# Residual adds of the three post-norms shared out between the Vector and Pool engines, and the sum of squares before the second block moved to the tensor engine

A Trainium2 kernel in raw Bass, reviewed for correctness before it was run.

## The reference

~~~python
import jax, jax.numpy as jnp
from jax import lax
import numpy as np
D_MODEL = 1024
BATCH = 1
SEQ = 512
DEPTH = 1
MIX_WIDTH = D_MODEL
CONV_WIDTH = MIX_WIDTH // 2
CONV_GROUPS = 8
CONV_K = 3
MLSTM_HEADS = 4
MLSTM_V_DIM = (MIX_WIDTH - CONV_WIDTH) // MLSTM_HEADS
MLSTM_QK_DIM = MLSTM_V_DIM // 2
CHUNK = 128
D_FF = 2816
FFN_RESIDUAL_SCALE = 0.5
EPS = 1e-6
NEG_INF = -1e30
IN_SIZES = (CONV_WIDTH, CONV_WIDTH, CONV_WIDTH,
            MLSTM_HEADS * MLSTM_QK_DIM, MLSTM_HEADS * MLSTM_QK_DIM,
            MLSTM_HEADS * MLSTM_V_DIM, MLSTM_HEADS * MLSTM_V_DIM,
            2 * MLSTM_HEADS, 2 * MLSTM_HEADS)
W_IN_COLS = sum(IN_SIZES)
def rmsnorm(x, g):
    x32 = x.astype(jnp.float32)
    y = x32 * lax.rsqrt(jnp.mean(x32 * x32, axis=-1, keepdims=True) + EPS)
    return (y * g.astype(jnp.float32)).astype(x.dtype)
def swiglu(x, w_in, w_out):
    gate, up = jnp.split(x @ w_in, 2, axis=-1)
    return (jax.nn.silu(gate) * up) @ w_out
def mlstm_chunkwise(q, k, v, li, lf):
    B, H, S, DK = q.shape
    DV = v.shape[-1]
    NC = S // CHUNK
    q = q.reshape(B, H, NC, CHUNK, DK)
    k = k.reshape(B, H, NC, CHUNK, DK)
    v = v.reshape(B, H, NC, CHUNK, DV)
    li = li.reshape(B, H, NC, CHUNK)
    lf = lf.reshape(B, H, NC, CHUNK)
    b = jnp.cumsum(lf, axis=-1)
    g = b[..., -1]
    causal = jnp.tril(jnp.ones((CHUNK, CHUNK), dtype=bool))
    D = jnp.where(causal, b[..., :, None] - b[..., None, :] + li[..., None, :], NEG_INF)
    m_intra = jnp.max(D, axis=-1)
    w = g[..., None] - b + li
    m_chunk = jnp.max(w, axis=-1)
    e = jnp.exp(w - m_chunk[..., None])
    C_chunk = jnp.einsum('bhcl,bhclk,bhclv->bhckv', e, k, v)
    n_chunk = jnp.einsum('bhcl,bhclk->bhck', e, k)
    def step(carry, inp):
        C, n, m = carry
        g_c, Cc, nc, mc = inp
        m_new = jnp.maximum(g_c + m, mc)
        a = jnp.exp(g_c + m - m_new)
        s = jnp.exp(mc - m_new)
        C_new = a[..., None, None] * C + s[..., None, None] * Cc
        n_new = a[..., None] * n + s[..., None] * nc
        return (C_new, n_new, m_new), (C, n, m)
    init = (jnp.zeros((B, H, DK, DV), jnp.float32),
            jnp.zeros((B, H, DK), jnp.float32),
            jnp.full((B, H), NEG_INF, jnp.float32))
    xs = (jnp.moveaxis(g, 2, 0), jnp.moveaxis(C_chunk, 2, 0),
          jnp.moveaxis(n_chunk, 2, 0), jnp.moveaxis(m_chunk, 2, 0))
    _, (C_prev, n_prev, m_prev) = lax.scan(step, init, xs)
    C_prev = jnp.moveaxis(C_prev, 0, 2)
    n_prev = jnp.moveaxis(n_prev, 0, 2)
    m_prev = jnp.moveaxis(m_prev, 0, 2)
    m_inter = b + m_prev[..., None]
    m_t = jnp.maximum(m_inter, m_intra)
    P = jnp.exp(D - m_t[..., None]) * jnp.einsum('bhctk,bhcsk->bhcts', q, k)
    inter = jnp.exp(m_inter - m_t)
    numer = inter[..., None] * jnp.einsum('bhctk,bhckv->bhctv', q, C_prev) \
        + jnp.einsum('bhcts,bhcsv->bhctv', P, v)
    denom = inter * jnp.einsum('bhctk,bhck->bhct', q, n_prev) + jnp.sum(P, axis=-1)
    h = numer / jnp.maximum(jnp.abs(denom), jnp.exp(-m_t))[..., None]
    return h.reshape(B, H, S, DV)
def mixer(xn, w_in, conv_w, conv_b, gate_i_bias, gate_f_bias, head_gain, w_out):
    Bsz, S, _ = xn.shape
    H, DK, DV = MLSTM_HEADS, MLSTM_QK_DIM, MLSTM_V_DIM
    split_points = [int(p) for p in np.cumsum(IN_SIZES)[:-1]]
    bg, cg, hc, q, k, v, o, ig, fg = jnp.split(xn @ w_in, split_points, axis=-1)
    u = cg * hc
    u = lax.conv_general_dilated(u, conv_w[:, None, :].astype(u.dtype), window_strides=(1,),
                                 padding=[(1, 1)], dimension_numbers=('NWC', 'WIO', 'NWC'),
                                 feature_group_count=CONV_WIDTH)
    y_conv = bg * (u + conv_b.astype(u.dtype))
    def heads(t, d):
        return t.reshape(Bsz, S, H, d).transpose(0, 2, 1, 3).astype(jnp.float32)
    qh = heads(q, DK) * (DK ** -0.5)
    kh = heads(k, DK)
    vh = heads(v, DV)
    li = (ig.astype(jnp.float32) + gate_i_bias.astype(jnp.float32)).reshape(Bsz, S, 2, H).transpose(2, 0, 3, 1)
    lf = jax.nn.log_sigmoid(fg.astype(jnp.float32) + gate_f_bias.astype(jnp.float32)).reshape(Bsz, S, 2, H).transpose(2, 0, 3, 1)
    h_fwd = mlstm_chunkwise(qh, kh, vh, li[0], lf[0])
    flip = lambda t: jnp.flip(t, axis=2)
    h_bwd = flip(mlstm_chunkwise(flip(qh), flip(kh), flip(vh), flip(li[1]), flip(lf[1])))
    h = h_fwd + h_bwd
    h = h * lax.rsqrt(jnp.mean(h * h, axis=-1, keepdims=True) + EPS) \
        * head_gain.astype(jnp.float32).reshape(H, 1, DV)
    h = h.transpose(0, 2, 1, 3).reshape(Bsz, S, H * DV).astype(xn.dtype)
    y_mlstm = jax.nn.sigmoid(o) * h
    return jnp.concatenate([y_conv, y_mlstm], axis=-1) @ w_out
def first_inputs(seed: int = 0) -> dict:
    key = jax.random.key(seed)
    ks = jax.random.split(key, 20)
    H = MLSTM_HEADS
    def nrm(k, shape, scale):
        return jax.random.normal(k, shape, jnp.float32) * scale
    def gain(k, n):
        return 1.0 + 0.05 * jax.random.normal(k, (DEPTH, n), jnp.float32)
    f_bias = jnp.tile(jnp.linspace(3.0, 6.0, H, dtype=jnp.float32), 2)[None, :] + nrm(ks[12], (DEPTH, 2 * H), 0.1)
    return {
        'x': jax.random.normal(ks[0], (BATCH, SEQ, D_MODEL), jnp.float32),
        'norm_ffn1_pre': gain(ks[1], D_MODEL),
        'norm_ffn1_post': gain(ks[2], D_MODEL),
        'w_ffn1_in': nrm(ks[3], (DEPTH, D_MODEL, 2 * D_FF), D_MODEL ** -0.5),
        'w_ffn1_out': nrm(ks[4], (DEPTH, D_FF, D_MODEL), D_FF ** -0.5),
        'norm_mix_pre': gain(ks[5], D_MODEL),
        'norm_mix_post': gain(ks[6], D_MODEL),
        'w_mix_in': nrm(ks[7], (DEPTH, D_MODEL, W_IN_COLS), D_MODEL ** -0.5),
        'conv_w': nrm(ks[8], (DEPTH, CONV_K, CONV_WIDTH), CONV_K ** -0.5),
        'conv_b': nrm(ks[9], (DEPTH, CONV_WIDTH), 0.02),
        'gate_i_bias': nrm(ks[10], (DEPTH, 2 * H), 0.1),
        'gate_f_bias': f_bias,
        'mlstm_norm': gain(ks[11], H * MLSTM_V_DIM),
        'w_mix_out': nrm(ks[13], (DEPTH, MIX_WIDTH, D_MODEL), MIX_WIDTH ** -0.5),
        'norm_ffn2_pre': gain(ks[14], D_MODEL),
        'norm_ffn2_post': gain(ks[15], D_MODEL),
        'w_ffn2_in': nrm(ks[16], (DEPTH, D_MODEL, 2 * D_FF), D_MODEL ** -0.5),
        'w_ffn2_out': nrm(ks[17], (DEPTH, D_FF, D_MODEL), D_FF ** -0.5),
    }
def first_block(x, norm_ffn1_pre, norm_ffn1_post, w_ffn1_in, w_ffn1_out,
              norm_mix_pre, norm_mix_post, w_mix_in, conv_w, conv_b,
              gate_i_bias, gate_f_bias, mlstm_norm, w_mix_out,
              norm_ffn2_pre, norm_ffn2_post, w_ffn2_in, w_ffn2_out):
    for l in range(DEPTH):
        h = swiglu(rmsnorm(x, norm_ffn1_pre[l]), w_ffn1_in[l], w_ffn1_out[l])
        x = x + FFN_RESIDUAL_SCALE * rmsnorm(h, norm_ffn1_post[l])
        h = mixer(rmsnorm(x, norm_mix_pre[l]), w_mix_in[l], conv_w[l], conv_b[l],
                  gate_i_bias[l], gate_f_bias[l], mlstm_norm[l], w_mix_out[l])
        x = x + rmsnorm(h, norm_mix_post[l])
        h = swiglu(rmsnorm(x, norm_ffn2_pre[l]), w_ffn2_in[l], w_ffn2_out[l])
        x = x + FFN_RESIDUAL_SCALE * rmsnorm(h, norm_ffn2_post[l])
    return x
N_HEADS = 16
HEAD_DIM = D_MODEL // N_HEADS
D_ATTN = N_HEADS * HEAD_DIM
BLOCK_Q = 128
SB_SCALE = HEAD_DIM ** -0.5
POOL_WINDOWS = (2, 4, 8, 16)
N_POOL_GROUPS = len(POOL_WINDOWS)
D_POOL = D_MODEL
POOL_GROUP_DIM = D_POOL // N_POOL_GROUPS
SPLITS = (D_ATTN, D_ATTN, D_ATTN, D_ATTN, D_POOL, D_POOL, D_MODEL, D_MODEL)
IN_COLS = sum(SPLITS)
def rms_norm(x, gain):
    xf = x.astype(jnp.float32)
    y = xf * lax.rsqrt(jnp.mean(xf * xf, axis=-1, keepdims=True) + EPS)
    return (y * gain.astype(jnp.float32)).astype(x.dtype)
def stick_breaking_attention(q, k, v):
    S = q.shape[2]
    outs = []
    for i in range(S // BLOCK_Q):
        q0, q1 = i * BLOCK_Q, (i + 1) * BLOCK_Q
        qb = q[:, :, q0:q1]
        kb = k[:, :, :q1]
        vb = v[:, :, :q1]
        z = jnp.einsum('bhqd,bhkd->bhqk', qb, kb).astype(jnp.float32) * SB_SCALE
        q_pos = jnp.arange(q0, q1)[:, None]
        k_pos = jnp.arange(q1)[None, :]
        mask = k_pos < q_pos
        log_1m_beta = jnp.where(mask, -jax.nn.softplus(z), 0.0)
        suffix = lax.cumsum(log_1m_beta, axis=3, reverse=True) - log_1m_beta
        w = jnp.where(mask, jnp.exp(jax.nn.log_sigmoid(z) + suffix), 0.0)
        outs.append(jnp.einsum('bhqk,bhkd->bhqd', w.astype(vb.dtype), vb))
    return jnp.concatenate(outs, axis=2)
def multiscale_causal_pool(u, pool_w, pool_scale):
    B, S, _ = u.shape
    uf = u.astype(jnp.float32)
    pos_count = jnp.arange(S) + 1
    diffs = []
    for g, win in enumerate(POOL_WINDOWS):
        ug = uf[:, :, g * POOL_GROUP_DIM:(g + 1) * POOL_GROUP_DIM]
        cs = jnp.cumsum(ug, axis=1)
        cs_shift = jnp.pad(cs, ((0, 0), (win, 0), (0, 0)))[:, :S]
        count = jnp.minimum(pos_count, win).astype(jnp.float32)[None, :, None]
        diffs.append((cs - cs_shift) / count - ug)
    d = jnp.stack(diffs, axis=2).astype(u.dtype)
    mixed = jnp.einsum('bsgc,gcd->bsgd', d, pool_w).reshape(B, S, D_POOL)
    return mixed * pool_scale
def hybrid_layer(x, c, norm_gain, w_ada, b_ada, w_in, pool_w, pool_scale,
                 w_branch_a, w_branch_b, w_out):
    B, S, D = x.shape
    mod = jax.nn.silu(c) @ w_ada + b_ada
    shift, scale, gate = jnp.split(mod, 3, axis=-1)
    h = rms_norm(x, norm_gain) * (1.0 + scale[:, None, :]) + shift[:, None, :]
    proj = h @ w_in
    offs = np.cumsum(SPLITS)[:-1].tolist()
    q, k, v, z_a, u, z_b, m_a, m_b = jnp.split(proj, offs, axis=-1)
    to_heads = lambda t: t.reshape(B, S, N_HEADS, HEAD_DIM).transpose(0, 2, 1, 3)
    attn = stick_breaking_attention(to_heads(q), to_heads(k), to_heads(v))
    attn = attn.transpose(0, 2, 1, 3).reshape(B, S, D_ATTN)
    p_a = (attn * jax.nn.silu(z_a)) @ w_branch_a
    pooled = multiscale_causal_pool(u, pool_w, pool_scale)
    p_b = (pooled * jax.nn.silu(z_b)) @ w_branch_b
    merged = jax.nn.sigmoid(m_a) * p_a + jax.nn.sigmoid(m_b) * p_b
    out = merged @ w_out
    return x + gate[:, None, :] * out
def second_inputs(seed: int = 0) -> dict:
    key = jax.random.key(seed)
    ks = jax.random.split(key, 13)
    f32 = jnp.float32
    nrm = lambda k, shape, s: jax.random.normal(k, shape, f32) * s
    return {
        "x": nrm(ks[0], (BATCH, SEQ, D_MODEL), 1.0),
        "c": nrm(ks[1], (BATCH, D_MODEL), 1.0),
        "norm_gain": 1.0 + nrm(ks[2], (DEPTH, D_MODEL), 0.05),
        "w_ada": nrm(ks[3], (DEPTH, D_MODEL, 3 * D_MODEL), 0.5 * D_MODEL ** -0.5),
        "b_ada": nrm(ks[4], (DEPTH, 3 * D_MODEL), 0.01),
        "w_in": nrm(ks[5], (DEPTH, D_MODEL, IN_COLS), D_MODEL ** -0.5),
        "pool_w": nrm(ks[6], (DEPTH, N_POOL_GROUPS, POOL_GROUP_DIM, POOL_GROUP_DIM), POOL_GROUP_DIM ** -0.5),
        "pool_scale": 1.0 + nrm(ks[7], (DEPTH, D_POOL), 0.1),
        "w_branch_a": nrm(ks[8], (DEPTH, D_ATTN, D_MODEL), D_ATTN ** -0.5),
        "w_branch_b": nrm(ks[9], (DEPTH, D_POOL, D_MODEL), D_POOL ** -0.5),
        "w_out": nrm(ks[10], (DEPTH, D_MODEL, D_MODEL), D_MODEL ** -0.5),
        "final_gain": 1.0 + nrm(ks[11], (D_MODEL,), 0.05),
    }
def second_block(x, c, norm_gain, w_ada, b_ada, w_in, pool_w, pool_scale,
              w_branch_a, w_branch_b, w_out, final_gain):
    for l in range(DEPTH):
        x = hybrid_layer(x, c, norm_gain[l], w_ada[l], b_ada[l], w_in[l], pool_w[l],
                         pool_scale[l], w_branch_a[l], w_branch_b[l], w_out[l])
    return rms_norm(x, final_gain)
def setup_inputs(seed=0):
    out = dict(first_inputs(seed))
    for name, value in second_inputs(seed + 1).items():
        if name != "x":
            out[name + "_2"] = value
    return out
def reference(
    x, norm_ffn1_pre, norm_ffn1_post, w_ffn1_in, w_ffn1_out, norm_mix_pre, norm_mix_post,
    w_mix_in, conv_w, conv_b, gate_i_bias, gate_f_bias, mlstm_norm, w_mix_out, norm_ffn2_pre,
    norm_ffn2_post, w_ffn2_in, w_ffn2_out, c_2, norm_gain_2, w_ada_2, b_ada_2, w_in_2, pool_w_2,
    pool_scale_2, w_branch_a_2, w_branch_b_2, w_out_2, final_gain_2,
):
    x = first_block(
        x, norm_ffn1_pre, norm_ffn1_post, w_ffn1_in, w_ffn1_out, norm_mix_pre, norm_mix_post,
        w_mix_in, conv_w, conv_b, gate_i_bias, gate_f_bias, mlstm_norm, w_mix_out,
        norm_ffn2_pre, norm_ffn2_post, w_ffn2_in, w_ffn2_out,
    )
    return second_block(
        x, c_2, norm_gain_2, w_ada_2, b_ada_2, w_in_2, pool_w_2, pool_scale_2, w_branch_a_2,
        w_branch_b_2, w_out_2, final_gain_2,
    )
_drawn_inputs = setup_inputs
def setup_inputs(seed=0):
    import zlib
    import numpy as np
    out = dict(_drawn_inputs(seed))
    spreads = {}
    factors = {'conv_b': 4.475,
     'gate_i_bias': 8.0,
     'mlstm_norm': 3.189,
     'norm_ffn2_post': 3.614,
     'norm_gain_2': 8.0,
     'b_ada_2': 8.0,
     'pool_scale_2': 8.0}
    for name, (base, spread) in spreads.items():
        noise = np.random.default_rng([zlib.crc32(name.encode()), seed]).standard_normal(out[name].shape)
        drawn = base * np.exp(spread * noise) if base else spread * noise
        out[name] = __import__('jax').numpy.asarray(drawn.astype(out[name].dtype))
    for name, factor in factors.items():
        out[name] = (out[name] * factor).astype(out[name].dtype)
    return out
~~~

## The kernel before

This version passed the check below.

Parts that the change does not touch are left out, as marked.

~~~python
import concourse.bass as bass
from concourse import mybir
from contextlib import ExitStack
fp32 = mybir.dt.float32
f32r = mybir.dt.float32r
bf16 = mybir.dt.bfloat16
ALU = mybir.AluOpType
ACT = mybir.ActivationFunctionType
AX = mybir.AxisListType
P = 128
T = 512
TB = T // P
D = 1024
KD = D // P
FF = 2816
KF = FF // P
SLOT = 2048
CB = SLOT // KD
EPS = 1e-6
NEG = -1e30
ORDER = [7, 6, 4, 0, 1, 2, 3, 5]
HEADS = 4
DK = 64
DV = 128
CONV = 512
QO, KO, VO, OO, GO = 3 * CONV, 3 * CONV + 256, 3 * CONV + 512, 3 * CONV + 1024, 3 * CONV + 1536
PAIRS = 8
WINDOWS = (2, 4, 8, 16)
ZSCALE = 0.125
NFI = 2 * FF // CB
NFO = KF // 2
S_F1I = 0
S_F1O = S_F1I + NFI
S_MIX = S_F1O + NFO
S_MO = S_MIX + 12
S_F2I = S_MO + 4
S_F2O = S_F2I + NFI
S_ATT = S_F2O + NFO
S_POOL = S_ATT + 2 * PAIRS
S_FIN = S_POOL + 9
S_OUT = S_FIN + 16
S_END = S_OUT + 4
POOL_ORDER = [("u", 0), ("u", 1), ("z", 0), ("u", 2), ("z", 1), ("u", 3), ("z", 2), ("z", 3)]
MIXER = [(0, "qk", {0: [("gates",), ("ada", 0)], 1: [("ada", 1)], 2: [("ada", 2)], 3: [("ada", 3)], 4: [("ada", 4), ("sums",)],
# ... lines 45 to 66 left out
WORK = {}
# ... lines 68 to 72 left out
MIX_OUT = (0, 2, 3, 1)
MIX_READ = {entry[:2]: n + 1 for n, entry in enumerate(MIXER)}
ATT_STEPS = {0: [("Q", 0, 0)], 1: [("V",), ("Q", 0, 1)], 2: [("Q", 0, 2)], 3: [("Q", 0, 3)],
# ... lines 76 to 78 left out
ATT_SPLIT = (1, 0)
# ... lines 80 to 94 left out
def program(nc, a, out):
    with ExitStack() as ctx:
        keep = ctx
        def sb(name, shape, dt=fp32, where=None):
            return (where or keep).enter_context(nc.sbuf_tensor(name, shape, dt))
        def sem(name):
            return ctx.enter_context(nc.semaphore(name))
# ... lines 102 to 144 left out
        with ExitStack() as phase:
# ... lines 146 to 151 left out
            E = sb("E", [P, 2, TB, T], where=phase)
# ... lines 153 to 176 left out
        with ExitStack() as phase:
# ... lines 178 to 200 left out
            mg = sb("mg", [P, KD, T], where=phase)
            sm = sb("sm", [P, 2, T], where=phase)
            sn = sb("sn", [P, 2, T], where=phase)
        sb2, m1, p2, m2, sz = tt, tt, sq, sq, h7
        ps = ctx.enter_context(nc.psum_tensor("ps", [P, 8, T], fp32))
        raw_full = [sem(f"raw_full{i}") for i in range(2)]
        hi_done, lo_done = sem("hi_done"), sem("lo_done")
        slot_used = sem("slot_used")
        x_in, par_in = sem("x_in"), sem("par_in")
        const_done, par_cols, par_ready = sem("const_done"), sem("par_cols"), sem("par_ready")
        xt_mm = sem("xt_mm")
        x_ready = sem("x_ready")
        sq_done, acc_step, sum_done = sem("sq_done"), sem("acc_step"), sem("sum_done")
        var_done, rstd_done, rb_done = sem("var_done"), sem("rstd_done"), sem("rb_done")
        bank_done = sem("bank_done")
        gt_done, ut_done = sem("gt_done"), sem("ut_done")
        t_done, ah_done, a_ready = sem("t_done"), sem("ah_done"), sem("a_ready")
        silu_done, hid_ready = sem("silu_done"), sem("hid_ready")
        rhi_done, rlo_done = sem("rhi_done"), sem("rlo_done")
        h7_done = sem("h7_done")
        sc_done, ada_in, ada_step, ada_mm, mod_done = sem("sc_done"), sem("ada_in"), sem("ada_step"), sem("ada_mm"), sem("mod_done")
        act_self, dve_self, pool_self = sem("act_self"), sem("dve_self"), sem("pool_self")
        gpad, gw_hi, gw_lo, gate_mm = sem("gpad"), sem("gw_hi"), sem("gw_lo"), sem("gate_mm")
        edges = sem("edges")
        z_done, abs_done, ln_done, rows_done, erow_done = sem("z_done"), sem("abs_done"), sem("ln_done"), sem("rows_done"), sem("erow_done")
        wk_mm, wk_free = sem("wk_mm"), sem("wk_free")
# ... lines 227 to 243 left out
        for name, rows in vectors:
            col[name] = n_par
            n_par += rows
        def pcol(name, k):
            return par[:, col[name] + k:col[name] + k + 1]
        def flat(ap):
            n = len(ap.shape)
            letters = " ".join("abc"[:n])
            return ap if n == 1 else ap.rearrange(f"{letters} -> ({letters})")
        def wview(name, k0=None):
            w = a[name]
            w = w.rearrange("o r c -> (o r) c") if len(w.shape) == 3 else w
            return w.rearrange("(k p) c -> p k c", p=P)
        W1I, W1O = wview("w_ffn1_in"), wview("w_ffn1_out")
        W2I, W2O = wview("w_ffn2_in"), wview("w_ffn2_out")
        WMI, WMO = wview("w_mix_in"), wview("w_mix_out")
        WHI, WHO = wview("w_in_2"), wview("w_out_2")
        WBA, WBB = wview("w_branch_a_2"), wview("w_branch_b_2")
        WAD = wview("w_ada_2")
        PWV = a["pool_w_2"].rearrange("o g (k p) c -> p (o g k) c", p=P)
        evacuated = {slot: (pf_done, n) for slot, n in MIX_READ.items()}
        R_F1, R_MO, R_F2, R_OUT = 0, NFO, NFO + 4, 2 * NFO + 4
        def whole(o, last, j):
            return (bank_done, 7 * o + j + 1) if j < 7 else (slot_used, last + 1)
        T_OF = {1: 0, 3: 1, 5: 2, 6: 3, 7: 4}
        OUT_ORDER = ORDER[1:] + ORDER[:1]
        OUT_ACT, OUT_DVE = [1, 4, 7], [0, 2, 3, 5, 6]
        def span(direction, b):
            return (b * P, T) if direction == 0 else (0, (b + 1) * P)
        def gc_at(i):
            return i * (i + 1) // 2 * P + i
        def wt_of(i):
            return Wt[:, i * (i + 1) // 2 * P:(i + 1) * (i + 2) // 2 * P]
        HALF = slice(0, DK), slice(DK, 2 * DK)
        block = ctx.enter_context(nc.Block())
        @block.sync
        def _(sp):
# ... lines 281 to 356 left out
        def _(pool):
# ... lines 358 to 364 left out
            for w in range(4):
                for t in range(WINDOWS[w]):
                    nc.gpsimd.memset(invc[:, w, t:t + 1], 1.0 / (t + 1))
            chain.link(nc.gpsimd.memset(maskS[:], 0.0))
            for m in (ident, identb):
                nc.gpsimd.affine_select(out=m[:], in_=m[:], compare_op=ALU.not_equal, fill=1.0, base=0,
                                        pattern=[[-1, P]], channel_multiplier=1)
            nc.gpsimd.affine_select(out=maskF[:], in_=maskF[:], compare_op=ALU.is_ge, fill=NEG, base=0,
                                    pattern=[[1, P]], channel_multiplier=-1)
            nc.gpsimd.affine_select(out=maskB[:], in_=maskB[:], compare_op=ALU.is_ge, fill=NEG, base=0,
                                    pattern=[[-1, P]], channel_multiplier=1)
            nc.gpsimd.affine_select(out=maskS[:], in_=maskS[:], compare_op=ALU.is_ge, fill=NEG, base=-1,
                                    pattern=[[-1, P]], channel_multiplier=1).then_inc(const_done, 1)
            def add_squares(stage):
                for j in range(1, 7):
                    pool.wait_ge(sq_done, 8 * stage + j + 1)
                    if j == 1 and stage:
                        pool.wait_ge(sum_done, stage)
                    if j > 1:
                        pool.wait_ge(acc_step, 6 * stage + j - 1)
                    nc.gpsimd.tensor_tensor(acc[:], sq[:, 0, :] if j == 1 else acc[:], sq[:, j % 2, :], ALU.add).then_inc(acc_step, 1)
            def add_residual(stage, x_stage):
                for j, k in enumerate(ORDER):
                    pool.wait_ge(t_done, 8 * T_OF[stage] + j + 1)
                    nc.gpsimd.tensor_tensor(xT[:, k, :], tt[:, j % 2, :], xT[:, k, :], ALU.add).then_inc(x_ready, 1)
            add_squares(0)
            pool.wait_ge(sc_done, 1)
            with pool.Fori(0, 3 * KD) as j:
                chain.enter(j, 3)
                pool.dma_start(ada_raw[:, :, :], WAD[:, :, bass.ds(j * P, P)]).then_inc(ada_in, 16)
                pool.wait_ge(ada_in, j * 16 + 16)
                chain.link(nc.gpsimd.tensor_tensor(ada_raw[:, :, :], ada_raw[:, :, :],
                                                   sc[:, :].unsqueeze(2).to_broadcast([P, KD, P]), ALU.mult))
                chain.link(nc.gpsimd.tensor_tensor(ada_raw[:, 0:4, :], ada_raw[:, 0:4, :], ada_raw[:, 4:8, :], ALU.add))
                chain.link(nc.gpsimd.tensor_tensor(ada_raw[:, 0:2, :], ada_raw[:, 0:2, :], ada_raw[:, 2:4, :], ALU.add))
                nc.gpsimd.tensor_tensor(ada[:, bass.ds(j * P, P)], ada_raw[:, 0, :], ada_raw[:, 1, :],
                                        ALU.add).then_inc(ada_step, 1)
                pool.wait_ge(ada_step, j + 1)
            chain.leave(3 * KD)
            pool.wait_ge(rlo_done, 2)
            nc.gpsimd.memset(gh[:].bitcast(fp32), 0.0)
            nc.gpsimd.memset(gl[:].bitcast(fp32), 0.0).then_inc(gpad, 1)
            add_residual(1, 1)
            pool.wait_ge(slot_used, S_MIX)
            nc.gpsimd.memset(vS[:, :, :, P:P + 1], 1.0)
            nc.gpsimd.memset(ux[:, :, 0:1], 0.0)
            nc.gpsimd.memset(ux[:, :, T + 1:T + 2], 0.0).then_inc(edges, 1)
            add_squares(2)
            add_residual(3, 2)
            add_squares(4)
            pool.wait_ge(slot_used, S_ATT)
            nc.gpsimd.memset(vph[:].bitcast(fp32), 0.0)
            for i in range(TB):
                nc.gpsimd.memset(Gc[:, gc_at(i + 1) - 1:gc_at(i + 1)], 1.0)
            nc.gpsimd.memset(vpl[:].bitcast(fp32), 0.0).then_inc(att_init, 1)
            add_squares(6)
            def lo(n, i=0):
                pool.wait_ge(hi_done, i * 2 + (n + 1))
                pool.wait_ge(lo_done, i * 2 + n)
                nc.gpsimd.tensor_tensor(wl[n % 2][:], raw[n % 2][:], wh[n % 2][:].bitcast(fp32), ALU.subtract).then_inc(lo_done, 1)
            with pool.Fori(0, PAIRS) as i:
                lo(S_ATT + 2, i)
                lo(S_ATT + 3, i)
            lo(S_POOL + 2)
            add_squares(7)
        @block.scalar
        def _(act):
            chain = Chain(act, act_self)
# ... lines 433 to 441 left out
                act.dma_start(gbias[64 + 32 * d:64 + 32 * d + HEADS, :],
                              a["gate_f_bias"][0:1, HEADS * d:HEADS * d + HEADS].rearrange("o h -> h o")).then_inc(par_in, 16)
            def hi(n, i=0):
                step = landed[n] - landed[n - 2] if n >= 2 else 16
                act.wait_ge(raw_full[n % 2], i * step + landed[n])
                if n >= 2:
                    act.wait_ge(slot_used, i * 2 + (n - 1))
                nc.scalar.activation(wh[n % 2][:], raw[n % 2][:], ACT.Copy).then_inc(hi_done, 1)
            def squares(stage, ready, banks=False):
                for j, k in enumerate(ORDER):
                    ready(j, k)
                    if j >= 2:
                        act.wait_ge(acc_step, 6 * stage + max(1, j - 2))
                    elif stage:
                        act.wait_ge(*((acc_step, 6 * stage) if j == 0 else (sum_done, stage)))
                    source = xT[:, k, :] if not banks else ps[:, k, :] if k < 7 else h7[:]
                    nc.scalar.activation(sq[:, j % 2, :], source, ACT.Square).then_inc(sq_done, 1)
            def root(stage):
                act.wait_ge(var_done, stage + 1)
                nc.scalar.activation(r4[:], r4[:], ACT.Sqrt).then_inc(rstd_done, 1)
            def load_root(n):
                nc.scalar.activation(scrap[:, n:n + 1], zero1[:], ACT.Sqrt)
            def pre_norm(stage, pre, x_stage, shift=False):
                squares(stage, lambda j, k: act.wait_ge(x_ready, 8 * x_stage + j + 1))
                root(stage)
                for j, k in enumerate(ORDER):
                    act.wait_ge(t_done, 8 * T_OF[stage] + j + 1)
                    if shift:
                        nc.scalar.activation(ah[:, k, :], tt[:, j % 2, :], ACT.Identity, bias=mod[:, k:k + 1]).then_inc(ah_done, 1)
                    else:
                        nc.scalar.activation(ah[:, k, :], tt[:, j % 2, :], ACT.Copy).then_inc(ah_done, 1)
            def scaled_hi(pre, x_stage, gain):
                for j, k in enumerate(ORDER):
                    act.wait_ge(x_ready, 8 * x_stage + j + 1)
                    nc.scalar.activation(ah[:, k, :], xT[:, k, :], ACT.Copy, scale=pcol(gain, k)).then_inc(ah_done, 1)
            def post_norm(stage, o, last):
                load_root(o)
# ... lines 479 to 527 left out
            hi(S_MIX + 1)
            def from_work(step, target, view=None):
                act.wait_ge(wk_mm, WORK[step])
                source = ps[:, 4 + WORK[step] % 2, :]
                nc.scalar.activation(target, source if view is None else view(source), ACT.Copy).then_inc(wk_free, 1)
            def mixer_step(kind, *step):
                if kind == "spread":
# ... lines 535 to 616 left out
            def att_step(step, r):
                kind, h = step[0], step[1] if len(step) > 1 else 0
                if kind == "Q":
                    i = step[2]
                    idx, n = 4 * h + i, (i + 1) * P
                    act.wait_ge(q_mm, r * 8 + (idx + 1))
                    act.wait_ge(w_done, r * 8 + max(idx - 1, 0))
                    nc.scalar.activation(g1[:, idx % 2, 0:n], ps[:, 4 + idx % 2, 0:n], ACT.Sigmoid, scale=-1.0)
                    nc.scalar.activation(be[:, idx % 2, 0:n], ps[:, 4 + idx % 2, 0:n], ACT.Sigmoid).then_inc(sig_done, 1)
# ... lines 626 to 733 left out
                        nc.scalar.activation(sn[:], ps[:, 0:2, :], ACT.Sigmoid).then_inc(sm_done, 1)
                        if last:
                            for unit in range(3):
                                out_hi(unit)
            branches(0)
            with act.Fori(1, 3) as c:
                branches(c)
            branches(3)
            out_hi(3)
            for j in range(2):
                hi(S_OUT + j + 2)
            load_root(3)
            squares(7, lambda j, k: act.wait_ge(x_ready, 8 * 4 + j + 1))
            root(7)
            act.wait_ge(rstd_done, 8)
            for n in OUT_ACT:
                act.wait_ge(ot_mm, n + 1)
                k = OUT_ORDER[n]
                for b in range(TB):
                    last = nc.scalar.activation(outS[:, b, k * P:(k + 1) * P], ps[:, k, b * P:(b + 1) * P], ACT.Copy, scale=r4[:, b:b + 1])
                last.then_inc(ota_done, 1)
        @block.vector
        def _(dve):
            chain = Chain(dve, dve_self)
            def lo(n, i=0):
                dve.wait_ge(hi_done, i * 2 + (n + 1))
                nc.vector.tensor_tensor(wl[n % 2][:], raw[n % 2][:], wh[n % 2][:].bitcast(fp32), ALU.subtract).then_inc(lo_done, 1)
            def variance(stage, bank, spread=True):
                dve.wait_ge(sum_done, stage + 1)
                chain.link(nc.vector.tensor_scalar(r4[:], ps[:, bank, 0:TB], 1.0 / D, EPS, ALU.mult, ALU.add))
                nc.vector.reciprocal(r4[:], r4[:]).then_inc(var_done, 1)
                dve.wait_ge(*((rb_done if spread else rstd_done), stage + 1))
            def pre_norm(stage, pre, gain, shift=False):
                variance(stage, 4)
                def scaled(j):
                    if j >= 2:
                        dve.wait_ge(a_ready, 8 * pre + j - 1)
                    k = ORDER[j]
                    nc.vector.scalar_tensor_tensor(tt[:, j % 2, :], xT[:, k, :], gain(k), ps[:, 4, :], ALU.mult, ALU.mult).then_inc(t_done, 1)
                scaled(0)
                for j, k in enumerate(ORDER):
# ... lines 775 to 777 left out
                    if shift:
                        nc.vector.scalar_tensor_tensor(al[:, k, :], tt[:, j % 2, :], mod[:, k:k + 1], ah[:, k, :].bitcast(fp32),
                                                       ALU.add, ALU.subtract).then_inc(a_ready, 1)
                    else:
                        nc.vector.tensor_tensor(al[:, k, :], tt[:, j % 2, :], ah[:, k, :].bitcast(fp32), ALU.subtract).then_inc(a_ready, 1)
            def scaled_lo(j, pre, gain):
                k = ORDER[j]
                dve.wait_ge(ah_done, 8 * pre + j + 1)
                nc.vector.scalar_tensor_tensor(al[:, k, :], xT[:, k, :], pcol(gain, k), ah[:, k, :].bitcast(fp32),
                                               ALU.mult, ALU.subtract).then_inc(a_ready, 1)
            def post_norm(stage, o, last, gain, x_stage, after=None):
                dve.wait_ge(*whole(o, last, 0))
                nc.vector.tensor_copy(h7[:], ps[:, 7, :]).then_inc(h7_done, 1)
                for j in range(1, 7):
                    dve.wait_ge(sq_done, 8 * stage + j + 1)
                    dve.wait_ge(*((sum_done, stage) if j == 1 else (acc_step, 6 * stage + j - 1)))
                    nc.vector.tensor_tensor(acc[:], sq[:, 0, :] if j == 1 else acc[:], sq[:, j % 2, :], ALU.add).then_inc(acc_step, 1)
                variance(stage, 7)
                chain.link(nc.vector.tensor_copy(rstd[:], ps[:, 7, :]))
                def scaled(j):
                    if j >= 2:
                        dve.wait_ge(x_ready, 8 * x_stage + j - 1)
                    k = ORDER[j]
                    dve.wait_ge(*whole(o, last, j))
                    nc.vector.scalar_tensor_tensor(tt[:, j % 2, :], ps[:, k, :] if k < 7 else h7[:], pcol(gain, k), rstd[:],
                                                   ALU.mult, ALU.mult).then_inc(t_done, 1)
                scaled(0)
                for j, k in enumerate(ORDER):
                    if j + 1 < KD:
                        scaled(j + 1)
                    if after is None:
                        dve.wait_ge(t_done, 8 * T_OF[stage] + j + 1)
                        nc.vector.tensor_tensor(xT[:, k, :], tt[:, j % 2, :], xT[:, k, :], ALU.add).then_inc(x_ready, 1)
                    elif j:
                        after(j - 1)
                if after:
                    after(KD - 1)
            def ffn(f, stage, base_in, base_out):
                r2 = rstd[:].unsqueeze(1).to_broadcast([P, 2, T])
                def unit(j, i=0):
                    dve.wait_ge(rhi_done, i * 2 + ((R_F1, R_F2)[f] + j + 1))
                    nc.vector.tensor_tensor(rl[:, j % 2, :, :], hid[:, bass.ds(i * 4 + 2 * j, 2), :],
                                            rh[:, j % 2, :, :].bitcast(fp32), ALU.subtract).then_inc(rlo_done, 1)
                def pair(i, units=()):
                    lo(base_in + 2, i)
                    if isinstance(i, int) and i == 0:
                        variance(stage, 4)
                        chain.link(nc.vector.tensor_copy(rstd[:], ps[:, 4, :]))
                    else:
                        dve.wait_ge(hid_ready, i + f * NFO)
                    dve.wait_ge(slot_used, i * 2 + (base_in + 1))
                    gate = ps[:, 6:8, :] if isinstance(i, int) and i == 0 else ps[:, 0:2, :]
                    nc.vector.tensor_tensor(gt[:], gate, r2, ALU.mult).then_inc(gt_done, 1)
                    for j in units:
# ... lines 832 to 850 left out
            for j, k in enumerate(ORDER):
                dve.wait_ge(xt_mm, j + 1)
                nc.vector.tensor_copy(xT[:, k, :], ps[:, j % 4, :]).then_inc(x_ready, 1)
            dve.wait_ge(xt_mm, KD + 1)
            chain.link(nc.vector.tensor_copy(par[:, 0:n_par], ps[:, 7, 0:n_par]))
# ... lines 856 to 873 left out
            def mixer_step(kind, *step):
# ... lines 875 to 883 left out
                elif kind == "rows" and step[0] == 0:
                    dve.wait_ge(gate_mm, 1)
                    nc.vector.tensor_tensor(zrow, ps[:, 6, :], rstd[:], ALU.mult).then_inc(zr_done, 1)
                    dve.wait_ge(z_done, 1)
                    nc.vector.scalar_tensor_tensor(lrow, zrow, -1.0, zrow, ALU.mult, ALU.min).then_inc(abs_done, 1)
                elif kind == "rows" and step[0] == 1:
# ... lines 890 to 899 left out
                    chain.link(nc.vector.scalar_tensor_tensor(erow[:], brow, -1.0, mrow[:], ALU.mult, ALU.subtract))
                    nc.vector.tensor_scalar(erow[:], erow[:], 88.0, None, ALU.min).then_inc(rows_done, 1)
                elif kind == "prep":
                    p, h, d = step
# ... lines 904 to 907 left out
                    nc.vector.scalar_tensor_tensor(dg, Mb[:, 2 * h + d, :].rearrange("p (b t) -> p b t", t=P), -1.0,
                                                   mask[:].unsqueeze(1).to_broadcast([P, TB, P]), ALU.mult, ALU.add).then_inc(dg_done, 1)
                elif kind == "weigh":
                    p, h, d = step
# ... lines 912 to 918 left out
                elif kind == "div":
# ... lines 920 to 931 left out
                    else:
                        chain.link(nc.vector.tensor_tensor(dt_[:].rearrange("p (w b d) -> p w b d", w=2, d=DV), numer, each, ALU.mult))
                        nc.vector.tensor_tensor(hs[:, h, :], hs[:, h, :], dt_[:], ALU.add).then_inc(h_done, 1)
                    dve.wait_ge(h_done, u + 1)
                elif kind == "hn":
# ... lines 937 to 972 left out
            for n, (p, what, during) in enumerate(MIXER):
# ... lines 974 to 981 left out
                if what == "qk":
                    if p:
                        dve.wait_ge(wk_free, WORK["S", 0, 1, TB - 1])
                    nc.vector.tensor_tensor(kS[:], ps[:, b + 1, :], rstd[:], ALU.mult)
                    nc.vector.scalar_tensor_tensor(qS[:], ps[:, b, :], ZSCALE, rstd[:], ALU.mult, ALU.mult).then_inc(pf_done, 1)
                    lo(S_MIX + n + 2)
                    dve.wait_ge(qk_hi, p + 1)
# ... lines 989 to 993 left out
                elif what == "v":
                    if p:
                        dve.wait_ge(wk_free, WORK["vt", 0, 1])
                    nc.vector.tensor_tensor(vT[:], sums, r2, ALU.mult).then_inc(pf_done, 1)
                elif what == "o":
                    nc.vector.tensor_tensor(sgo[:, 2 * p:2 * p + 2, :], sums, r2, ALU.mult).then_inc(pf_done, 1)
                elif what == "cg":
                    if p:
                        dve.wait_ge(*evacuated[0, "hc"])
                    nc.vector.tensor_tensor(cgS[:], sums, rsq.unsqueeze(1).to_broadcast([P, 2, T]), ALU.mult).then_inc(pf_done, 1)
                elif what == "hc":
                    dve.wait_ge(*evacuated[p, "cg"])
                    dve.wait_ge(edges, 1)
                    nc.vector.tensor_tensor(ux[:, :, 1:T + 1], cgS[:], sums, ALU.mult).then_inc(pf_done, 1)
                elif what == "bg":
                    nc.vector.tensor_tensor((yA, yB)[p][:, 0:2, :], ct[:], sums, ALU.mult).then_inc(pf_done, 1)
            for j in range(2):
                unit = MIX_OUT[2 + j]
# ... lines 1012 to 1024 left out
            def att_step(step, r):
                kind, h = step[0], step[1] if len(step) > 1 else 0
                if kind == "Q":
# ... lines 1028 to 1031 left out
                    chain.link(nc.vector.tensor_tensor_scan(Gc[:, at:at + n][:, ::-1], g1[:, idx % 2, 0:n][:, ::-1],
                                                            zero1[:].to_broadcast([P, n]), 1.0, ALU.mult, ALU.add))
                    dve.wait_ge(t_mm, r * 8 + max(idx - 3, 0))
                    nc.vector.tensor_tensor(wt_of(i), be[:, idx % 2, 0:n], Gc[:, at + 1:at + n + 1], ALU.mult).then_inc(w_done, 1)
                elif kind == "V":
# ... lines 1037 to 1146 left out
            def branches(c):
                last = isinstance(c, int) and c == 3
                for j in range(4):
# ... lines 1150 to 1152 left out
                    if j == 1:
# ... lines 1154 to 1156 left out
                        nc.vector.tensor_tensor(m1[:], sm[:], ps[:, 2:4, :], ALU.mult).then_inc(m_done, 1)
                    elif j == 2 and last:
                        for unit in range(3):
                            out_lo(unit)
                    elif j == 3:
                        dve.wait_ge(sm_done, c * 2 + 2)
                        dve.wait_ge(slot_used, c * 4 + (n + 1))
                        nc.vector.tensor_tensor(m2[:], sn[:], ps[:, 2:4, :], ALU.mult).then_inc(m_done, 1)
                        dve.wait_ge(m_done, c * 2 + 2)
                        nc.vector.tensor_tensor(mg[:, bass.ds(c * 2, 2), :], m1[:], m2[:], ALU.add).then_inc(mg_done, 1)
            branches(0)
            with dve.Fori(1, 3) as c:
                branches(c)
            branches(3)
            out_lo(3)
            for j in range(2):
                lo(S_OUT + j + 2)
            def gained(j):
                k = ORDER[j]
                dve.wait_ge(x_ready, 8 * 4 + j + 1)
                if j >= 3:
                    dve.wait_ge(ot_mm, j - 2)
                target = h7[:] if k == 7 else tt[:, j % 2, :]
                nc.vector.tensor_scalar(target, xT[:, k, :], pcol("final_gain_2", k), None, ALU.mult).then_inc(t_done, 1)
            for j, k in enumerate(ORDER):
                dve.wait_ge(*whole(3, S_END - 1, j))
                nc.vector.scalar_tensor_tensor(xT[:, k, :], ps[:, k, :], mod[:, 16 + k:17 + k], xT[:, k, :], ALU.mult, ALU.add).then_inc(x_ready, 1)
                if j:
                    gained(j - 1)
            gained(KD - 1)
            variance(7, 7, spread=False)
            for n in OUT_DVE:
                dve.wait_ge(ot_mm, n + 1)
                k = OUT_ORDER[n]
                nc.vector.tensor_tensor(outS[:, :, k * P:(k + 1) * P], ps[:, k, :].rearrange("p (b d) -> p b d", d=P),
                                        r4[:].unsqueeze(2).to_broadcast([P, TB, P]), ALU.mult).then_inc(otv_done, 1)
        @block.tensor
        def _(pe):
            def three(bank, w, m, start, stop):
                nc.tensor.matmul(bank, w[0], m[0], start=start, stop=False)
                nc.tensor.matmul(bank, w[0], m[1], start=False, stop=False)
                return nc.tensor.matmul(bank, w[1], m[0], start=False, stop=stop)
            def in_slot(n, i, banks, moving, steps=None, ready=None, each=2):
                pe.wait_ge(lo_done, i * each + (n + 1))
                for j, k in enumerate(ORDER):
# ... lines 1202 to 1209 left out
                last.then_inc(slot_used, 1)
            def out_slot(n, i, moving, ready, first=False, blocks=range(KD), before=None):
                pe.wait_ge(lo_done, i * 2 + (n + 1))
                pe.wait_ge(rlo_done, ready)
# ... lines 1214 to 1220 left out
                end.then_inc(slot_used, 1)
            def last_slot(n, moving, ready, o, stage, before=None, whole_bank=None):
                pe.wait_ge(lo_done, n + 1)
                pe.wait_ge(rlo_done, ready)
                for j, c in enumerate(ORDER):
                    for kk in range(2):
                        at = slice(kk * D + c * P, kk * D + (c + 1) * P)
                        end = three(ps[:, c, :], (wh[n % 2][:, at], wl[n % 2][:, at]), (moving[0][:, kk, :], moving[1][:, kk, :]),
                                    False, kk == 1)
                    end.then_inc(bank_done if j < 7 else slot_used, 1)
                    if j >= 2 and whole_bank:
                        whole_bank(j - 2)
                before()
                sums(stage, 7)
                for j in (6, 7):
                    if whole_bank:
                        whole_bank(j)
            def sums(stage, bank):
                for step in range(2):
                    if step == 0:
                        pe.wait_ge(acc_step, 6 * stage + 6)
                    else:
                        pe.wait_ge(sq_done, 8 * stage + 8)
                    source = acc[:] if step == 0 else sq[:, 1, :]
                    for b in range(TB):
                        last = nc.tensor.matmul(ps[:, bank, b:b + 1], source[:, b * P:(b + 1) * P], ones[:, 0:1],
                                                start=step == 0 and b == 0, stop=step == 1 and b == TB - 1)
                last.then_inc(sum_done, 1)
            def spread(stage, bank):
                pe.wait_ge(rstd_done, stage + 1)
                for b in range(TB):
                    last = nc.tensor.transpose(ps[:, bank, b * P:(b + 1) * P], r4[:, b:b + 1].to_broadcast([P, P]), ident[:])
                last.then_inc(rb_done, 1)
            def ffn(f, pre, stage, base_in, base_out, o):
                def pair(i):
                    first = isinstance(i, int) and i == 0
                    if not first:
                        pe.wait_ge(gt_done, i + f * NFO)
                        in_slot(base_in, i, 0, (ah, al))
                    else:
                        if f:
                            pe.wait_ge(t_done, 8 * T_OF[3] + 2)
                        in_slot(base_in, 0, 6, (ah, al), ready=pre)
                    if f or not first:
# ... lines 1265 to 1286 left out
                last_slot(base_out + 10, (rh[:, 0, :, :], rl[:, 0, :, :]), (R_F1, R_F2)[f] + 11, o, stage + 1,
                          lambda: pe.wait_ge(h7_done, o + 1))
                spread(stage + 1, 7)
            pe.wait_ge(const_done, 1)
            pe.wait_ge(x_in, 16 * TB)
            for j, k in enumerate(ORDER):
                if j >= 4:
                    pe.wait_ge(x_ready, j - 3)
                for b in range(TB):
                    last = nc.tensor.transpose(ps[:, j % 4, b * P:(b + 1) * P], xtok[:, b, k * P:(k + 1) * P], ident[:])
                last.then_inc(xt_mm, 1)
            pe.wait_ge(par_in, 16 * (len(vectors) + 5))
            nc.tensor.transpose(ps[:, 7, 0:n_par], par_rows[0:n_par, :], ident[0:n_par, 0:n_par]).then_inc(xt_mm, 1)
            ffn(0, 0, 0, S_F1I, S_F1O, 0)
            def use_work(*step):
# ... lines 1302 to 1304 left out
            def mixer_step(kind, *step):
                if kind == "gates":
                    pe.wait_ge(gw_lo, 1)
                    pe.wait_ge(t_done, 8 * T_OF[1] + 2)
                    for j, k in enumerate(ORDER):
                        pe.wait_ge(a_ready, 8 * 1 + j + 1)
# ... lines 1311 to 1336 left out
                elif kind == "S":
# ... lines 1338 to 1340 left out
                    nc.tensor.matmul(bank, k2m[:, h, at], q2m[:, h, :], start=True, stop=False)
                    nc.tensor.matmul(bank, k2m[HALF[h], h, at], ql[HALF[h], :], start=False, stop=True).then_inc(wk_mm, 1)
                elif kind == "vt":
                    p, h = step
# ... lines 1345 to 1381 left out
                    pe.wait_ge(h_done, 8)
                if c == 0:
                    pe.wait_ge(*evacuated[1, "hc"])
                if c == 2:
                    pe.wait_ge(*evacuated[1, "bg"])
            for j in range(3):
                moving = (yh[:, j, :, :], yl[:, j, :, :]) if j < 2 else (ah[:, 0:2, :], al[:, 0:2, :])
                out_slot(S_MO + j, 0, moving, R_MO + j + 1, first=j == 0, blocks=[4, 5, 6, 7, 0, 1, 2, 3], before=free if j == 0 else None)
            last_slot(S_F2I - 1, (ah[:, 2:4, :], al[:, 2:4, :]), R_MO + 4, 1, 3, lambda: pe.wait_ge(h7_done, 2))
            spread(3, 7)
            ffn(1, 2, 4, S_F2I, S_F2O, 2)
            pe.wait_ge(t_done, 8 * T_OF[5] + 3)
            sums(6, 4)
            spread(6, 4)
            def att_step(step, r):
                kind, h = step[0], step[1] if len(step) > 1 else 0
                if kind == "Q":
                    i = step[2]
                    idx, n = 4 * h + i, (i + 1) * P
                    if idx == 0:
                        pe.wait_ge(qe_done, r * 3 + 3)
                        pe.wait_ge(ke_done, r + 1)
                    pe.wait_ge(sig_done, r * 8 + max(idx - 1, 0))
                    bank, d = ps[:, 4 + idx % 2, :], slice(DK * h, DK * h + DK)
                    nc.tensor.matmul(bank[:, 0:n], q2[:, h, i * P:n], k2[:, h, 0:n], start=True, stop=False)
                    nc.tensor.matmul(bank[:, 0:n], q2[d, h, i * P:n], kl[d, 0:n], start=False, stop=False)
                    nc.tensor.matmul(bank[:, i * P:n], identb[:], maskS[:], start=False, stop=True).then_inc(q_mm, 1)
                elif kind == "V":
                    pe.wait_ge(ve_done, r + 1)
# ... lines 1411 to 1498 left out
            def turn(j):
                k = ORDER[j]
                pe.wait_ge(t_done, 8 * T_OF[7] + j + 1)
                for b in range(TB):
                    source = h7[:, b * P:(b + 1) * P] if k == 7 else tt[:, j % 2, b * P:(b + 1) * P]
# ... lines 1504 to 1508 left out
def kernel(**inputs):
# ... lines 1510 to 1515 left out
    for name, value in inputs.items():
        value = np.ascontiguousarray(value)
        arrays["in_" + name] = value
        aps[name] = nc.dram_tensor("in_" + name, value.shape, m.dt.from_np(value.dtype), kind="ExternalInput").ap()
    out = nc.dram_tensor("out_0", (1, T, D), m.dt.float32, kind="ExternalOutput").ap()
# ... lines 1521 to 1523 left out
~~~

## The change

The change shortens the serial stretch between each post-norm and the norm that follows it. In the first two post-norms the Vector engine adds the first block, ORDER[0] = 7, itself, after scaling it with the spread rstd read from PSUM, and Pool adds the other seven. In the third post-norm Vector adds the even steps and Pool the odd ones, with a new semaphore `x_odd` for Pool's share. The squares of stage 6 are no longer folded into `acc` by Pool: the tensor engine sums each one into bank 4 as it arrives and frees the `sq` half through `sq_summed`.

~~~diff
--- before.py
+++ after.py
@@ -209,9 +209,11 @@
         x_in, par_in = sem("x_in"), sem("par_in")
         const_done, par_cols, par_ready = sem("const_done"), sem("par_cols"), sem("par_ready")
         xt_mm = sem("xt_mm")
         x_ready = sem("x_ready")
+        x_odd = sem("x_odd")
         sq_done, acc_step, sum_done = sem("sq_done"), sem("acc_step"), sem("sum_done")
+        sq_summed = sem("sq_summed")
         var_done, rstd_done, rb_done = sem("var_done"), sem("rstd_done"), sem("rb_done")
         bank_done = sem("bank_done")
         gt_done, ut_done = sem("gt_done"), sem("ut_done")
         t_done, ah_done, a_ready = sem("t_done"), sem("ah_done"), sem("a_ready")
@@ -264,8 +266,9 @@
         evacuated = {slot: (pf_done, n) for slot, n in MIX_READ.items()}
         R_F1, R_MO, R_F2, R_OUT = 0, NFO, NFO + 4, 2 * NFO + 4
         def whole(o, last, j):
             return (bank_done, 7 * o + j + 1) if j < 7 else (slot_used, last + 1)
+        ACC = {stage: 6 * (stage - (stage > 6)) for stage in range(8)}
         T_OF = {1: 0, 3: 1, 5: 2, 6: 3, 7: 4}
         OUT_ORDER = ORDER[1:] + ORDER[:1]
         OUT_ACT, OUT_DVE = [1, 4, 7], [0, 2, 3, 5, 6]
         def span(direction, b):
@@ -380,12 +383,12 @@
                     pool.wait_ge(sq_done, 8 * stage + j + 1)
                     if j == 1 and stage:
                         pool.wait_ge(sum_done, stage)
                     if j > 1:
-                        pool.wait_ge(acc_step, 6 * stage + j - 1)
+                        pool.wait_ge(acc_step, ACC[stage] + j - 1)
                     nc.gpsimd.tensor_tensor(acc[:], sq[:, 0, :] if j == 1 else acc[:], sq[:, j % 2, :], ALU.add).then_inc(acc_step, 1)
             def add_residual(stage, x_stage):
-                for j, k in enumerate(ORDER):
+                for j, k in list(enumerate(ORDER))[1:]:
                     pool.wait_ge(t_done, 8 * T_OF[stage] + j + 1)
                     nc.gpsimd.tensor_tensor(xT[:, k, :], tt[:, j % 2, :], xT[:, k, :], ALU.add).then_inc(x_ready, 1)
             add_squares(0)
             pool.wait_ge(sc_done, 1)
@@ -416,9 +419,12 @@
             nc.gpsimd.memset(vph[:].bitcast(fp32), 0.0)
             for i in range(TB):
                 nc.gpsimd.memset(Gc[:, gc_at(i + 1) - 1:gc_at(i + 1)], 1.0)
             nc.gpsimd.memset(vpl[:].bitcast(fp32), 0.0).then_inc(att_init, 1)
-            add_squares(6)
+            for j in range(1, KD, 2):
+                k = ORDER[j]
+                pool.wait_ge(t_done, 8 * T_OF[5] + j + 1)
+                nc.gpsimd.tensor_tensor(xT[:, k, :], tt[:, j % 2, :], xT[:, k, :], ALU.add).then_inc(x_odd, 1)
             def lo(n, i=0):
                 pool.wait_ge(hi_done, i * 2 + (n + 1))
                 pool.wait_ge(lo_done, i * 2 + n)
                 nc.gpsimd.tensor_tensor(wl[n % 2][:], raw[n % 2][:], wh[n % 2][:].bitcast(fp32), ALU.subtract).then_inc(lo_done, 1)
@@ -450,20 +456,20 @@
             def squares(stage, ready, banks=False):
                 for j, k in enumerate(ORDER):
                     ready(j, k)
                     if j >= 2:
-                        act.wait_ge(acc_step, 6 * stage + max(1, j - 2))
+                        act.wait_ge(*((sq_summed, j - 1) if stage == 6 else (acc_step, ACC[stage] + max(1, j - 2))))
                     elif stage:
-                        act.wait_ge(*((acc_step, 6 * stage) if j == 0 else (sum_done, stage)))
+                        act.wait_ge(*((acc_step, ACC[stage]) if j == 0 and stage != 7 else (sum_done, stage)))
                     source = xT[:, k, :] if not banks else ps[:, k, :] if k < 7 else h7[:]
                     nc.scalar.activation(sq[:, j % 2, :], source, ACT.Square).then_inc(sq_done, 1)
             def root(stage):
                 act.wait_ge(var_done, stage + 1)
                 nc.scalar.activation(r4[:], r4[:], ACT.Sqrt).then_inc(rstd_done, 1)
             def load_root(n):
                 nc.scalar.activation(scrap[:, n:n + 1], zero1[:], ACT.Sqrt)
             def pre_norm(stage, pre, x_stage, shift=False):
-                squares(stage, lambda j, k: act.wait_ge(x_ready, 8 * x_stage + j + 1))
+                squares(stage, lambda j, k: act.wait_ge(*((x_ready, 8 * x_stage + j // 2 + 1) if j % 2 == 0 else (x_odd, j // 2 + 1))))
                 root(stage)
                 for j, k in enumerate(ORDER):
                     act.wait_ge(t_done, 8 * T_OF[stage] + j + 1)
                     if shift:
@@ -742,9 +748,9 @@
             out_hi(3)
             for j in range(2):
                 hi(S_OUT + j + 2)
             load_root(3)
-            squares(7, lambda j, k: act.wait_ge(x_ready, 8 * 4 + j + 1))
+            squares(7, lambda j, k: act.wait_ge(x_ready, 8 * 4 - 4 + j + 1))
             root(7)
             act.wait_ge(rstd_done, 8)
             for n in OUT_ACT:
                 act.wait_ge(ot_mm, n + 1)
@@ -789,28 +795,36 @@
                 dve.wait_ge(*whole(o, last, 0))
                 nc.vector.tensor_copy(h7[:], ps[:, 7, :]).then_inc(h7_done, 1)
                 for j in range(1, 7):
                     dve.wait_ge(sq_done, 8 * stage + j + 1)
-                    dve.wait_ge(*((sum_done, stage) if j == 1 else (acc_step, 6 * stage + j - 1)))
+                    dve.wait_ge(*((sum_done, stage) if j == 1 else (acc_step, ACC[stage] + j - 1)))
                     nc.vector.tensor_tensor(acc[:], sq[:, 0, :] if j == 1 else acc[:], sq[:, j % 2, :], ALU.add).then_inc(acc_step, 1)
                 variance(stage, 7)
-                chain.link(nc.vector.tensor_copy(rstd[:], ps[:, 7, :]))
                 def scaled(j):
                     if j >= 2:
-                        dve.wait_ge(x_ready, 8 * x_stage + j - 1)
+                        if after:
+                            dve.wait_ge(x_ready, 8 * x_stage + j - 1)
+                        else:
+                            dve.wait_ge(*((x_ready, 8 * x_stage + j // 2) if j % 2 == 0 else (x_odd, j // 2)))
                     k = ORDER[j]
                     dve.wait_ge(*whole(o, last, j))
-                    nc.vector.scalar_tensor_tensor(tt[:, j % 2, :], ps[:, k, :] if k < 7 else h7[:], pcol(gain, k), rstd[:],
+                    nc.vector.scalar_tensor_tensor(tt[:, j % 2, :], ps[:, k, :] if j else h7[:], pcol(gain, k), rstd[:] if j else ps[:, 7, :],
                                                    ALU.mult, ALU.mult).then_inc(t_done, 1)
+                def added(j):
+                    k = ORDER[j]
+                    dve.wait_ge(t_done, 8 * T_OF[stage] + j + 1)
+                    nc.vector.tensor_tensor(xT[:, k, :], tt[:, j % 2, :], xT[:, k, :], ALU.add).then_inc(x_ready, 1)
                 scaled(0)
-                for j, k in enumerate(ORDER):
+                chain.link(nc.vector.tensor_copy(rstd[:], ps[:, 7, :]))
+                if after:
+                    added(0)
+                for j in range(KD):
                     if j + 1 < KD:
                         scaled(j + 1)
-                    if after is None:
-                        dve.wait_ge(t_done, 8 * T_OF[stage] + j + 1)
-                        nc.vector.tensor_tensor(xT[:, k, :], tt[:, j % 2, :], xT[:, k, :], ALU.add).then_inc(x_ready, 1)
-                    elif j:
+                    if after and j:
                         after(j - 1)
+                    elif not after and j % 2 == 0:
+                        added(j)
                 if after:
                     after(KD - 1)
             def ffn(f, stage, base_in, base_out):
                 r2 = rstd[:].unsqueeze(1).to_broadcast([P, 2, T])
@@ -1172,9 +1186,9 @@
             for j in range(2):
                 lo(S_OUT + j + 2)
             def gained(j):
                 k = ORDER[j]
-                dve.wait_ge(x_ready, 8 * 4 + j + 1)
+                dve.wait_ge(x_ready, 8 * 4 - 4 + j + 1)
                 if j >= 3:
                     dve.wait_ge(ot_mm, j - 2)
                 target = h7[:] if k == 7 else tt[:, j % 2, :]
                 nc.vector.tensor_scalar(target, xT[:, k, :], pcol("final_gain_2", k), None, ALU.mult).then_inc(t_done, 1)
@@ -1237,9 +1251,9 @@
                         whole_bank(j)
             def sums(stage, bank):
                 for step in range(2):
                     if step == 0:
-                        pe.wait_ge(acc_step, 6 * stage + 6)
+                        pe.wait_ge(acc_step, ACC[stage] + 6)
                     else:
                         pe.wait_ge(sq_done, 8 * stage + 8)
                     source = acc[:] if step == 0 else sq[:, 1, :]
                     for b in range(TB):
@@ -1390,9 +1404,14 @@
             last_slot(S_F2I - 1, (ah[:, 2:4, :], al[:, 2:4, :]), R_MO + 4, 1, 3, lambda: pe.wait_ge(h7_done, 2))
             spread(3, 7)
             ffn(1, 2, 4, S_F2I, S_F2O, 2)
             pe.wait_ge(t_done, 8 * T_OF[5] + 3)
-            sums(6, 4)
+            for j in range(KD):
+                pe.wait_ge(sq_done, 8 * 6 + j + 1)
+                for b in range(TB):
+                    last = nc.tensor.matmul(ps[:, 4, b:b + 1], sq[:, j % 2, b * P:(b + 1) * P], ones[:, 0:1],
+                                            start=j == 0 and b == 0, stop=j == KD - 1 and b == TB - 1)
+                last.then_inc(sq_summed if j < KD - 1 else sum_done, 1)
             spread(6, 4)
             def att_step(step, r):
                 kind, h = step[0], step[1] if len(step) > 1 else 0
                 if kind == "Q":
~~~

## The check

The check is the build for the chip, then a run in the instruction-level simulator with its race detector on. The run must end, and the outputs must be finite and agree with the reference within bounds. The ways it can end:

A. it passes
B. a data race: two accesses to the same memory (SBUF, PSUM or DRAM) that nothing orders, a PSUM bank conflict among them
C. a semaphore race: a wait that different increments can meet, or an increment or clear that is not ordered with a wait and can change what the wait sees
D. deadlock or hang: instructions wait on each other for ever, whether the build finds the cycle, the simulator stops, or the run times out
E. NaN or inf turns up in an output or on the way
F. wrong values: finite, but they differ from the reference by more than the check allows
G. a read of memory that was never written or still holds another tile's data, or an access out of bounds
H. the build refuses the kernel: no space, an operand or instruction that the hardware rules do not allow, or a check of the builder such as low-precision accumulation
I. the chip stops the program with an error

## The review, before the run

**`x_ready` with two writers (stages 1 and 3).** This is the riskiest place. DVE issues `scaled(0)`, the rstd copy, `added(0)` (`x_ready` 8x+1), then `scaled(1)`. Pool's first add waits `t_done` 8T+2, which only `scaled(1)` raises, so Pool's increments 8x+2 to 8x+8 follow DVE's. This relies on in-order completion within DVE. The passing version relies on the same thing: `kS` carries no increment and is covered by the `pf_done` of `qS`. The next DVE increment, a stage later, follows Pool's last one through ACT's `scaled_hi`, `ah_done` and `scaled_lo`. The increments are therefore totally ordered and each stage still adds eight.

**`x_ready` and `x_odd` (stage 5).**
- The count starts at 24. DVE adds j=0,2,4,6, giving 25 to 28; Pool alone raises `x_odd` to 1 to 4.
- ACT's stage-6 squares wait 24 + j//2 + 1 on even j (25 to 28) and j//2 + 1 on odd j (1 to 4).
- The final adds start from 28. Both later waits use `8 * 4 - 4 + j + 1`, which is 29 to 36.
- `pre_norm` on ACT indexes `T_OF[stage]`, and 6 is the only pre-norm stage in that table. The even/odd wait therefore cannot affect stages 0, 2 and 4.

**`tt` halves.**
- Stage 5: `scaled(2)`, `(4)`, `(6)` wait `x_ready` 25, 26, 27; `scaled(3)`, `(5)`, `(7)` wait `x_odd` 1, 2, 3. Each is the add that read the same half two steps earlier.
- Every even add is issued before the scale that waits for it: `added(2)` comes at loop step 2 and `scaled(4)` at step 3.
- Stages 1 and 3: `scaled(2)` waits for DVE's own `added(0)`, and `scaled(3)` for Pool's j=1.
- Stage 6 rewrites `tt` only after `rb_done`, which follows all eight squares and so all of Pool's adds.

**Deadlock.** Pool reaches the odd adds after `slot_used >= S_ATT`. PE's `last_slot` raises that before its `h7_done` wait, so it needs nothing from DVE's scaling. PE's `t_done` 19 needs only `scaled(2)`. ACT's j=2 square needs `sq_summed` 1, which PE gives after square 0. No cycle.

**`sq`, stage 6.** j=0 waits `acc_step` 36, the end of stage 5's adds on half 0. j=1 waits `sum_done` 6, PE's read of half 1. j>=2 waits `sq_summed` j-1, raised after PE reads square j-2. PE raises 7 in all and the largest wait is 6.

**`acc_step`.** Stage 6 contributes none, so `ACC[7]` = 36. Pool takes it to 42 and `sums(7, ...)` waits 42. Stage 7's squares 0 and 1 both wait `sum_done` 7. `m2`, which aliases `sq`, is finished because `x_ready` 29 follows it in DVE order.

**Bank 4.** ORDER[2] is 4, so `t_done` 19 means DVE has evacuated it. One start at j=0, b=0 clears the bank; the other three columns overwrite, then accumulate. This is the zero-region rule on the Trainium skill's "PSUM — Partial Sum Buffer" page, and the old `sums` used the same idiom. Nobody reads the bank before `sum_done`. `spread(6, 4)` waits `rstd_done`, after the variance read.

**Bank 7.** `scaled(0)` takes `h7` from SBUF and one PSUM operand, then the linked copy reads the bank again. The visible PE writes that follow wait `t_done` 8T+2, and `scaled(1)` comes after the linked copy. `rstd` is first read at j=1. ORDER[0]=7, so `if j else h7[:]` selects the same block as before.

**xT.** Pool and DVE write different blocks. Later readers are ordered through `x_ready` and `x_odd`, directly or by way of `ah_done`, `sq_done` and `sum_done`.

**Numerics and build.** The same fp32 squares are added in PSUM in another order. Shapes match the old `sums`. There are two more semaphores.

Least trust: the mixed DVE/Pool increments of `x_ready`, and any omitted line that still waits on an old `x_ready` or `acc_step` total.

A 88%, B 3%, C 4%, D 2%, E 0.5%, F 1%, G 0.5%, H 0.5%, I 0.5%.
Forecast: A.

## The result

The version passed the check.

## Which parts matter

Each of these was run through the same check:

- the change without its part at lines 420 to 456 (from `add_squares(6)`) of the kernel before: deadlocked ("DeadlockException: Deadlock detected! / simulate(): machine quiescent with 40 timeline(s) still parked — deadlock: /   core 0 I-1259: parked on SemWait { wait: SyncWait { sync_type: semaphore, id: 112, ant_name: Some("x_odd"), wait_mode: sem_ge_imm, wait_value: Some(1), wait_reg: None }, receive_overhead_ns: 4 }")
- the change without its part at lines 793 to 1176 (from `dve.wait_ge(*((sum_done, stage) if j == 1 else (acc_step, 6 * stage + `) of the kernel before: deadlocked ("DeadlockException: Deadlock detected! / simulate(): machine quiescent with 57 timeline(s) still parked — deadlock: /   core 0 I-120: parked on SemWait { wait: SyncWait { sync_type: semaphore, id: 103, ant_name: Some("lo_done"), wait_mode: sem_ge_imm, wait_value: Some(35), wait_reg: None }, receive_overhead_ns: 0 }")
- the change without its part at lines 1241 to 1394 (from `pe.wait_ge(acc_step, 6 * stage + 6)`) of the kernel before: deadlocked ("DeadlockException: Deadlock detected! / simulate(): machine quiescent with 53 timeline(s) still parked — deadlock: /   core 0 I-1253: parked on SemWait { wait: SyncWait { sync_type: semaphore, id: 116, ant_name: Some("sq_summed"), wait_mode: sem_ge_imm, wait_value: Some(1), wait_reg: None }, receive_overhead_ns: 8 }")

## Why

The run passed, so no wait hung, the race detector raised nothing, and the values agreed with the reference. Where a line and a run both bear on a place, they are named together.

**`x_ready` in stages 1 and 3 has two writers.** DVE issues `scaled(0)`, the linked copy, `added(0)`, then `scaled(1)`. Pool's first add waits `t_done` 8T+2, which only `scaled(1)` raises. DVE's increment to 8x+1 therefore comes before Pool's to 8x+2 through 8x+8. Had `added(0)` stood after `scaled(1)`, as the old loop's order would put it, either engine could have met the wait of `scaled(2)`. That is not run.

The run without lines 793 to 1176 fits DVE's add being needed. There `add_residual` skips j=0 and DVE does not take it over. `x_ready` starts at 8 and gains seven, so it stops at 15, while `scaled_hi` waits for 16 at its last step. The printed park is a wait for `lo_done` 35, the low half of slot `S_MIX + 1` = 34. That fits a stall at the end of the first post-norm, but the chain between the two runs through omitted lines.

**`x_odd` in stage 5.** DVE takes `x_ready` from 24 to 28 and Pool takes `x_odd` to 4. ACT's squares wait up to 28 and 4. DVE's `scaled(3)`, `(5)`, `(7)` wait `x_odd` 1, 2, 3, so within the stage no half of `tt` is rewritten under Pool's add. In the run without lines 420 to 456, which also puts back ACT's old `acc_step` waits in `squares`, Pool enters `add_squares(6)` and never raises `x_odd`. ACT's j=1 square and DVE's `scaled(3)` both wait `x_odd` 1. The tool printed a park on exactly that value; which of the two it was is not printed.

**`sq` in stage 6.** From j=2 on, square j waits `(sq_summed, j - 1)`, and PE raises it after reading square j-2, the last user of that half. PE raises seven and the largest wait is six. A wait of j-2 would have let ACT rewrite a half while PE reads it (not run). In the run without lines 1241 to 1394, PE stands at `sums(6, 4)`. It waits there for `acc_step` 42, and `acc_step` stays at 36. ACT's j=2 square waits `sq_summed` 1, which nothing raises. The tool printed that wait.

**Shifted totals.** Stage 6 no longer adds to `acc_step`, so `ACC[7]` is 36. The four adds moved to `x_odd` explain `8 * 4 - 4 + j + 1`, which gives 29 to 36. The old form would have asked for up to 40 (not run on its own).

**PSUM.** `scaled(0)` reads `h7` from SBUF and bank 7 as its only PSUM operand. In bank 4, one start at j=0, b=0 opens all four columns. PE waits `t_done` 19, so `scaled(2)`, which reads bank ORDER[2] = 4, has finished.

**Not settled.** All three runs remove one side of a changed handshake and deadlock on counts. None removes a single wait, so which of the waits are needed and which are already covered by others is not shown. No timing is shown either.

## On a chip

The order of DVE's and Pool's increments of `x_ready` rests on DVE finishing its instructions in order; the Trainium skill's page "PSUM — Partial Sum Buffer" calls the ScalarE, VectorE and GpSimd queues strict FIFO, which is the order of the queue; it does not state there that their instructions complete in order. The page "SBUF — State Buffer" of the same skill says a Vector instruction with two SBUF inputs and a GpSimd instruction that reads SBUF lock each other out, so on a chip the shared adds may overlap less than intended; nothing shown measures that.

## The review in hindsight

The review was right, and the step that decided it was following each shared counter through the printed code with numbers. It took `x_ready` as 24 to 28, `x_odd` as 1 to 4, `sq_summed` as seven raised against a largest wait of six, and `ACC[7]` as 36. The three left-out runs fail on these same handshakes: `x_odd` 1, `sq_summed` 1, and a stall that fits an `x_ready` total one short.

It also put its least trust in a sound place, the mixed increments of `x_ready`, and closed it by the order of `added(0)` before `scaled(1)`. Its remaining doubt, an omitted line that still waits on an old total, could not be closed from the printed code; the pass closes it.

One small gap remains: it lists the waits as sufficient but does not say which are redundant. For example, `sum_done` 7 before stage 7's square 0 sits behind an `x_ready` 29 wait that already comes later than stage 6's reads.

## What to carry to other kernels

When work moves from one engine to another, check that both sides of each semaphore still agree: in the runs above, each part left out stranded a wait on `x_odd`, on `sq_summed` or, it seems, behind a total one short. When increments leave a shared counter, recompute every later absolute wait on it, to the end of the kernel. When two engines raise one counter, check every hand-over between them, there and back, for an edge that orders the one engine's increments before the other's.
